# A change to a kernel

A Trainium2 kernel in Tile for eight cores. Each change is traced through the code before it is run; then its result is given, and at the end why.

## The inputs

From the reference program:

~~~python
D_MODEL = 2048
BATCH = 1
SEQ = 256
DEPTH = 1
CHUNK = 64
Q_BLOCK = 128
ATTN_WIDTH = D_MODEL // 2
ATTN_HEAD_DIM = 128
ATTN_HEADS = ATTN_WIDTH // ATTN_HEAD_DIM
CONV_CH = D_MODEL // 4
DW_CONV_LEN = 31
LRU_WIDTH = D_MODEL // 4
LRU_BLOCKS = 4
LRU_BLOCK_DIM = LRU_WIDTH // LRU_BLOCKS
LRU_CONV_LEN = 4
LRU_C = 8.0
MIX_WIDTH = ATTN_WIDTH + CONV_CH + LRU_WIDTH
IN_COLS = 3 * ATTN_WIDTH + 2 * CONV_CH + 2 * LRU_WIDTH
SPLITS = [ATTN_WIDTH, 2 * ATTN_WIDTH, 3 * ATTN_WIDTH,
          3 * ATTN_WIDTH + CONV_CH, 3 * ATTN_WIDTH + 2 * CONV_CH,
          3 * ATTN_WIDTH + 2 * CONV_CH + LRU_WIDTH]
D_FF = -(-8 * D_MODEL // (3 * 256)) * 256
EPS = 1e-6
kernel_name = "hybrid_stickbreak_conformer_rglru_block"
_first_inputs = setup_float32
_narrow_inputs = setup_float32
~~~

The reference program's inputs, by name, type and shape, before any split over the cores:

~~~text
x: bfloat16 [1, 256, 2048]
w_in: bfloat16 [1, 2048, 5120]
w_out: bfloat16 [1, 2048, 2048]
g_pre_mix: bfloat16 [1, 2048]
g_post_mix: bfloat16 [1, 2048]
g_pre_ffn: bfloat16 [1, 2048]
g_post_ffn: bfloat16 [1, 2048]
g_attn_grp: bfloat16 [1, 1024]
g_conv_grp: bfloat16 [1, 512]
g_lru_grp: bfloat16 [1, 512]
dw_conv_w: bfloat16 [1, 31, 512]
dw_conv_b: bfloat16 [1, 512]
conv_ln_g: bfloat16 [1, 512]
conv_ln_b: bfloat16 [1, 512]
lru_conv_w: bfloat16 [1, 4, 512]
lru_conv_b: bfloat16 [1, 512]
lru_w_a: bfloat16 [1, 4, 128, 128]
lru_b_a: bfloat16 [1, 512]
lru_w_i: bfloat16 [1, 4, 128, 128]
lru_b_i: bfloat16 [1, 512]
lru_lambda: bfloat16 [1, 512]
w_gate: bfloat16 [1, 2048, 5632]
w_up: bfloat16 [1, 2048, 5632]
w_down: bfloat16 [1, 5632, 2048]
~~~

## The kernel

This version passes the check below.

~~~python
import contextlib
import numpy as np
import ml_dtypes
import concourse.bass as bass
from concourse import mybir
BF = mybir.dt.bfloat16
F32 = mybir.dt.float32
AF = mybir.ActivationFunctionType
OP = mybir.AluOpType
ET = mybir.EngineType
AX = mybir.AxisListType
CORES = ("core_a", "core_b", "hbm")
ALL = [list(range(8))]
EPS = 1e-6
def input_shard_spec():
    return {
        "w_gate": (None, None, CORES),
        "w_up": (None, None, CORES),
        "w_down": (None, CORES, None),
        "w_out": (None, None, CORES),
    }
def _consts():
    p = np.arange(128)
    negtri = -(p[:, None] >= p[None, :]).astype(np.float32)
    negmask = np.where(p[:, None] >= p[None, :], -1e30, 0.0)
    early = np.concatenate([negtri, negmask, 0 * negmask, negmask], axis=1)
    big = np.zeros((128, 136))
    big[p, (p % 16) * 8 + 7] = 1.0
    esel = np.zeros((128, 128))
    for cb in range(8):
        esel[cb, :] = (p % 8 == cb)
    late = np.concatenate([esel, big], axis=1)
    return early.astype(ml_dtypes.bfloat16), late.astype(ml_dtypes.bfloat16)
def _consts32():
    p = np.arange(128)
    grp = (p[:, None] // 8 == p[None, :] // 8).astype(np.float32)
    selc = np.zeros((16, 256), np.float32)
    selc[0:8:2, 0:128] = 1.0 / 512
    selc[1:8:2, 128:256] = 1.0 / 512
    return grp, selc
def kernel(tc, ins, outs):
    nc = tc.nc
    V, S, G, PE = nc.vector, nc.scalar, nc.gpsimd, nc.tensor
    x = ins["x"]
    out = outs[0]
    iddram = nc.inline_tensor(np.eye(128).astype(ml_dtypes.bfloat16), name="kc_id")
    c_early, c_late = _consts()
    c_grp, c_selc = _consts32()
    edram = nc.inline_tensor(c_early, name="kc_early")
    ldram = nc.inline_tensor(c_late, name="kc_late")
    gdram = nc.inline_tensor(c_grp, name="kc_grp")
    sdram = nc.inline_tensor(c_selc, name="kc_selc")
    rdram = nc.inline_tensor(np.repeat((np.arange(8) >= 4).astype(np.float32)[:, None], 128, 1), name="kc_role")
    def after(d, *earlier):
        for e in earlier:
            tc.add_manual_dep(d.ins, e.ins.name,
                              mybir.DependencyInfo(mybir.DependencyClass.Sync, mybir.DependencyReason.DATA), reason="dma order")
        return d
    with tc.sbuf_pool(name="per", bufs=1) as per, tc.psum_pool(name="misc", bufs=1) as misc, \
            tc.manual_schedule(engines={ET.PE, ET.Activation, ET.DVE, ET.SP}):
        def T(shape, dt, name):
            return per.tile(shape, dt, name=name)
        def MM(shape, dt, name):
            return misc.tile(shape, dt, name=name, tag="mm", bufs=2)
        def small(name, w=1, dt=F32):
            return T([128, w], dt, name)
        early = contextlib.ExitStack()
        e1 = early.enter_context(tc.sbuf_pool(name="e1", bufs=1))
        def E1(shape, dt, name):
            return e1.tile(shape, dt, name=name)
        S.preload_act_table_set("natural_log_exp_and_others")
        zt = T([128, 512], BF, "zt")
        V.memset(zt[:], 0.0)
        ones32_t = T([128, 128], F32, "ones32")
        V.memset(ones32_t[:], 1.0)
        ones32 = ones32_t[:]
        negones32_t = E1([128, 128], F32, "negones32")
        V.memset(negones32_t[:], -1.0)
        ones_t = T([128, 128], BF, "ones")
        V.memset(ones_t[:], 1.0)
        ones = ones_t[:]
        onehot = T([128, 2, 2], BF, "onehot")
        V.memset(onehot[:], 0.0)
        V.memset(onehot[:, 0, 0:1], 1.0)
        V.memset(onehot[:, 1, 1:2], 1.0)
        xa = [(T, E1)[h]([128, 2048], BF, f"xa{h}") for h in range(2)]
        xd = []
        ident_t = T([128, 128], BF, "ident")
        ident = ident_t[:]
        prm = T([16, 128], BF, "prm")
        prt = T([36, 128], BF, "prt")
        prb = T([27, 128], BF, "prb")
        for c in range(2):
            for h in range(2):
                xd.append(nc.sync.dma_start(out=xa[h][:, c * 1024:(c + 1) * 1024], in_=x[0, h * 128:(h + 1) * 128, c * 1024:(c + 1) * 1024]))
        nc.scalar.dma_start(out=ident, in_=iddram[:, :])
        nc.scalar.dma_start(out=prm[:], in_=ins["g_pre_mix"][0].rearrange("(k p) -> k p", p=128))
        pid = nc.partition_id()
        blk = pid & 3
        flag = T([128, 1], F32, "flag")
        nc.scalar.dma_start(out=flag[:], in_=rdram[bass.ds(pid, 1), :].rearrange("a (p b) -> (a p) b", b=1))
        nc.scalar.dma_start(out=prt[0:31, :], in_=ins["dw_conv_w"][0, :, bass.ds(blk * 128, 128)])
        nc.scalar.dma_start(out=prt[31:35, :], in_=ins["lru_conv_w"][0, :, bass.ds(blk * 128, 128)])
        nc.scalar.dma_start(out=prt[35:36, :], in_=ins["lru_lambda"][:, bass.ds(blk * 128, 128)])
        col512 = ["g_conv_grp", "g_lru_grp", "dw_conv_b", "lru_conv_b", "conv_ln_g", "conv_ln_b", "lru_b_a", "lru_b_i"]
        for i, n in ((2, "dw_conv_b"), (3, "lru_conv_b"), (6, "lru_b_a"), (7, "lru_b_i")):
            G.dma_start(out=prb[1 + i:2 + i, :], in_=ins[n][:, bass.ds(blk * 128, 128)])
        G.dma_start(out=prb[11:27, :], in_=ins["g_pre_ffn"][0].rearrange("(k p) -> k p", p=128))
        for i, n in ((4, "conv_ln_g"), (5, "conv_ln_b"), (0, "g_conv_grp"), (1, "g_lru_grp")):
            G.dma_start(out=prb[1 + i:2 + i, :], in_=ins[n][:, bass.ds(blk * 128, 128)])
        G.dma_start(out=prb[0:1, :], in_=ins["g_attn_grp"][:, bass.ds(pid * 128, 128)])
        G.dma_start(out=prb[9:11, :], in_=ins["g_pre_ffn"][0, bass.ds(pid * 256, 256)].rearrange("(k p) -> k p", p=128))
        wai = T([128, 2, 128], BF, "wai")
        cbe = E1([128, 512], BF, "cbe")
        cbl = T([128, 264], BF, "cbl")
        grp_t = T([128, 128], F32, "grp")
        selc = T([16, 256], F32, "selc")
        grp = grp_t[:]
        negtri, mask3 = cbe[:, 0:128], cbe[:, 128:512]
        esel, big = cbl[:, 0:128], cbl[:, 128:264]
        win = E1([128, 16, 640], BF, "win")
        wi = ins["w_in"]
        ca = 3072 + (pid & 4) * 256 + blk * 128
        cols = [ca, ca + 512, pid * 128, 1024 + pid * 128, 2048 + pid * 128]
        wind = []
        for n, (i, k0, k1) in enumerate(((0, 0, 8), (1, 0, 8), (0, 8, 16), (1, 8, 16), (2, 0, 8), (2, 8, 16), (3, 0, 16), (4, 0, 16))):
            d = nc.sync.dma_start(out=win[:, k0:k1, i * 128:(i + 1) * 128],
                                  in_=wi[0, k0 * 128:k1 * 128, bass.ds(cols[i], 128)].rearrange("(k p) c -> p k c", p=128))
            if n:
                after(d, xd[2] if n == 1 else xd[3] if n == 2 else wind[n - 3])
            if n == 6:
                nc.sync.dma_start(out=wai[:, 0, :], in_=ins["lru_w_a"][0, bass.ds(blk, 1)].rearrange("n i o -> (n i) o"))
                nc.sync.dma_start(out=wai[:, 1, :], in_=ins["lru_w_i"][0, bass.ds(blk, 1)].rearrange("n i o -> (n i) o"))
                nc.sync.dma_start(out=cbe[:], in_=edram[:, :])
                nc.sync.dma_start(out=selc[:], in_=sdram[:, :])
            wind.append(d)
        epst = small("epst")
        V.memset(epst[:], EPS)
        def rs(dst, src, n):
            S.activation(dst, src, AF.Ln, scale=1.0 / n, bias=epst[:])
            S.activation(dst, dst, AF.Exp, scale=-0.5)
        lnrow = T([2, 256], F32, "lnrow")
        lnall = T([16, 256], F32, "lnall")
        payf = [T([128, 130], F32, f"pay{h}") for h in range(2)]
        pay = [t[:].bitcast(BF) for t in payf]
        rcvf = [T([128, 8, 130], F32, f"rcv{h}") for h in range(2)]
        rcv = [t[:].bitcast(BF) for t in rcvf]
        pay2f = [T([128, 131], F32, f"pay2{h}") for h in range(2)]
        pay2 = [t[:].bitcast(BF) for t in pay2f]
        rcv2f = [T([128, 8, 131], F32, f"rcv2{h}") for h in range(2)]
        rcv2 = [t[:].bitcast(BF) for t in rcv2f]
        pay3f = [T([128, 129], F32, f"pay3{h}") for h in range(2)]
        pay3 = [t[:].bitcast(BF) for t in pay3f]
        own3f = [T([128, 129], F32, f"own3{h}") for h in range(2)]
        own3 = [t[:].bitcast(BF) for t in own3f]
        PW = ((1024, 1024), (1024, 768, 256))
        srow = [T([1, 128], F32, f"srow{h}") for h in range(2)]
        srall = [T([128, 128], F32, f"srall{h}") for h in range(2)]
        for t in srall:
            G.memset(t[:], 0.0)
        fall = [T([128, 8, 256], BF, f"fall{h}") for h in range(2)]
        def xchg(stream, items):
            with tc.collective(replica_groups=ALL, shared_outs=[o for o, _, _ in items], sems=len(items), stream=stream) as cc:
                todo = []
                for sem, (o, i, kw) in zip(cc.sems, items):
                    inc = cc.remote_dma_broadcast_einops(o, i, remote_sem=sem, **kw)
                    todo.append((sem, inc, o))
                for sem, inc, o in todo:
                    cc.wait_inc(sem, inc, acquire=[o])
        uT = E1([128, 16, 256], BF, "uT")
        xgT = T([128, 16, 256], BF, "xgT")
        ss = small("ss", 2)
        rx = small("rx", 2)
        prmT = T([128, 16], F32, "prmT")
        prtT = T([128, 36], F32, "prtT")
        prbT = T([128, 27], F32, "prbT")
        wo = T([128, 16, 256], BF, "wo")
        xcol = [E1([128, 256], BF, f"xcol{h}") for h in range(2)]
        xown = [T([128, 256], BF, f"xown{h}") for h in range(2)]
        gpm = T([128, 256], BF, "gpm")
        gpf = T([128, 256], BF, "gpf")
        wgu = T([128, 16, 1408], BF, "wgu")
        wd = T([128, 6, 2048], BF, "wd")
        G.memset(wd[64:128, 5, :], 0.0)
        wq = []
        def wload(d, *gate):
            after(d, *([wq[-3]] if len(wq) >= 3 else []), *gate)
            wq.append(d)
        def wgu_piece(i, *gate):
            q, g = divmod(i, 2)
            wload(nc.sync.dma_start(out=wgu[:, 2 * q:2 * q + 2, g * 704:(g + 1) * 704],
                                    in_=ins[("w_gate", "w_up")[g]][0, q * 256:(q + 1) * 256].rearrange("(k p) c -> p k c", p=128)), *gate)
        with early, tc.psum_pool(name="ps1", bufs=1) as ps1:
            flb = ps1.tile([128, 512], F32, name="flb", tag="flb", bufs=1)
            def fill(n):
                for _ in range(n):
                    PE.matmul(flb[:], lhsT=zt[:, 0:128], rhs=zt[:], start=True, stop=True)
            fill(5)
            def ptr_(dst, src, n):
                pp = MM([128, n], BF, "pp")
                PE.transpose(pp[:], src[:], ident[0:n, 0:n])
                V.tensor_copy(dst[:], pp[:])
            def xtr(h, o):
                tp = ps1.tile([128, 8, 128], BF, name="tp", tag="tr", bufs=2)
                for k in range(8):
                    PE.transpose(tp[:, k, :], xa[h][:, (o * 8 + k) * 128:(o * 8 + k + 1) * 128], ident)
                return tp
            def xev(dst, tp, h, o, gT, g0, act):
                if act:
                    for k in range(8):
                        S.activation(dst[:, o * 8 + k, h * 128:(h + 1) * 128], tp[:, k, :], AF.Copy, scale=gT[:, g0 + o * 8 + k:g0 + o * 8 + k + 1])
                else:
                    V.tensor_tensor(dst[:, o * 8:o * 8 + 8, h * 128:(h + 1) * 128], tp[:],
                                    gT[:, g0 + o * 8:g0 + o * 8 + 8].unsqueeze(2).to_broadcast([128, 8, 128]), OP.mult)
            sqj = fall[1][:].rearrange("p a b -> p (a b)")
            ss4 = small("ss4", 4)
            flm, nfl, nfl2 = small("flm"), small("nfl"), small("nfl2")
            for c in range(2):
                for h in range(2):
                    cs = slice(c * 1024, (c + 1) * 1024)
                    S.activation(sqj[:, cs], xa[h][:, cs], AF.Square, accum_out=ss4[:, 2 * c + h:2 * c + h + 1])
            def proj(i, ks=range(16), p=None):
                if p is None:
                    p = ps1.tile([128, 256], F32, name="pj", tag="pj", bufs=2)
                for k in ks:
                    PE.matmul(p[:], lhsT=win[:, k, i * 128:(i + 1) * 128], rhs=uT[:, k, :], start=(k == 0), stop=(k == 15))
                return p
            tps = xtr(0, 0)
            ptr_(prmT, prm, 16)
            xev(uT, tps, 0, 0, prmT, 0, False)
            xev(uT, xtr(1, 0), 1, 0, prmT, 0, False)
            fill(2)
            V.tensor_scalar(flm[:], flag[:], 0.5, 0.5, OP.mult, OP.add)
            V.tensor_scalar(nfl[:], flag[:], -1.0, 1.0, OP.mult, OP.add)
            V.tensor_scalar(nfl2[:], flag[:], -0.5, 0.5, OP.mult, OP.add)
            xev(uT, xtr(0, 1), 0, 1, prmT, 0, False)
            fill(1)
            tps = xtr(1, 1)
            pa = proj(0, range(0, 8))
            pb = proj(1, range(0, 8))
            xev(uT, tps, 1, 1, prmT, 0, False)
            V.tensor_tensor(ss[:], ss4[:, 0:2], ss4[:, 2:4], OP.add)
            rs(rx[:], ss[:], 2048)
            ptr_(prtT, prt, 36)
            la1, la2, cl = small("la1"), small("la2"), small("cl")
            S.activation(la1[:], prtT[:, 35:36], AF.Abs)
            S.activation(la1[:], la1[:], AF.Exp, scale=-1.0)
            S.activation(la1[:], la1[:], AF.Ln, bias=1.0)
            S.preload_act_table_set("exp_and_others")
            pa = proj(0, range(8, 16), pa)
            taps = small("taps", 31)
            dgx = E1([128, 2, 128], F32, "dgx")
            V.tensor_scalar(taps[:], prtT[:, 0:31], nfl[:], None, OP.mult)
            V.scalar_tensor_tensor(taps[:, 27:31], prtT[:, 31:35], flag[:], taps[:, 27:31], OP.mult, OP.add)
            for h in range(2):
                V.tensor_scalar(dgx[:, h, :], ident, rx[:, h:h + 1], None, OP.mult)
            diag = E1([128, 31, 128], BF, "diag")
            def mkdiag(a, b, eng=V):
                for k in range(a, b):
                    eng.tensor_scalar(diag[:, k, :], ident, taps[:, k:k + 1], None, OP.mult)
            ident32 = E1([128, 128], F32, "ident32")
            mkdiag(24, 31, G)
            mkdiag(0, 8)
            prb_ = MM([128, 256], F32, "prb_")
            PE.matmul(prb_[:], lhsT=ones32, rhs=dgx[:].rearrange("p h t -> p (h t)"), start=True, stop=True)
            pb = proj(1, range(8, 16), pb)
            rb = E1([128, 256], F32, "rb")
            V.tensor_copy(rb[:], prb_[:])
            aT = E1([128, 256], F32, "aT")
            V.scalar_tensor_tensor(aT[:], pa[:], flm[:], rb[:], OP.mult, OP.mult)
            mkdiag(8, 10)
            def col(i):
                return prbT[:, i:i + 1]
            upad = E1([128, 286], BF, "upad")
            V.memset(upad[:, 0:30], 0.0)
            bT = E1([128, 256], F32, "bT")
            sg = E1([128, 256], F32, "sg")
            b2 = E1([128, 256], F32, "b2")
            V.tensor_tensor(bT[:], pb[:], rb[:], OP.mult)
            S.activation(sg[:], bT[:], AF.Tanh, scale=nfl2[:])
            S.activation(b2[:], bT[:], AF.Square)
            xt00 = xtr(0, 0)
            mkdiag(10, 12)
            V.scalar_tensor_tensor(upad[:, 30:286], sg[:], 1.0, aT[:], OP.add, OP.mult)
            mkdiag(12, 24)
            pc = ps1.tile([128, 256], F32, name="pc", tag="pj", bufs=2)
            pq = proj(2, range(0, 8))
            def conv(a, b):
                for k in range(a, b):
                    PE.matmul(pc[:], lhsT=diag[:, k, :], rhs=upad[:, k:k + 256], start=(k == 0), stop=(k == 30))
            conv(0, 6)
            ptr_(prbT, prb, 27)
            conv(6, 31)
            def pick(a, b, name, w=1):
                t = small(name + "t", w)
                r = small(name, w)
                V.tensor_scalar(t[:], a, nfl[:], None, OP.mult)
                V.scalar_tensor_tensor(r[:], b, flag[:], t[:], OP.mult, OP.add)
                return r
            G.tensor_scalar(b2[:], b2[:], 0.044715, 1.0, OP.mult, OP.add)
            G.tensor_tensor(b2[:], b2[:], bT[:], OP.mult)
            xev(xgT, xt00, 0, 0, prbT, 11, True)
            S.activation(b2[:], b2[:], AF.Tanh, scale=0.7978845608028654)
            fl4 = small("fl4")
            V.tensor_scalar(fl4[:], flag[:], 0.25, None, OP.mult)
            G.tensor_scalar(b2[:], b2[:], 1.0, fl4[:], OP.add, OP.mult)
            G.tensor_tensor(b2[:], b2[:], bT[:], OP.mult)
            negtri32 = E1([128, 128], F32, "negtri32")
            G.tensor_copy(negtri32[:], negtri)
            G.tensor_copy(ident32[:], ident)
            cbias = pick(col(3), col(4), "cbias")
            nba = small("nba", 2)
            V.tensor_scalar(nba[:], prbT[:, 7:9], 0.5, None, OP.mult)
            V.tensor_scalar(la2[:], prtT[:, 35:36], -1.0, 0.0, OP.mult, OP.max)
            V.tensor_tensor(la2[:], la2[:], la1[:], OP.add)
            V.tensor_scalar(cl[:], la2[:], -4.0, None, OP.mult)
            nlb, m80b, tiny = small("nlb"), small("m80b"), small("tiny")
            V.memset(tiny[:], 1e-18)
            V.tensor_scalar(nlb[:], col(6), -1.0, None, OP.mult)
            V.tensor_scalar(m80b[:], col(6), -1.0, -42.0, OP.mult, OP.add)
            pq = proj(2, range(8, 13), pq)
            y12 = E1([128, 2, 256], BF, "y12")
            y1 = E1([128, 256], F32, "y1")
            V.tensor_scalar(y12[:, 0, :], pc[:], cbias[:], None, OP.add)
            S.activation(y12[:, 1, :], y12[:, 0, :], AF.Square)
            V.tensor_scalar(y1[:], pc[:], cbias[:], None, OP.add)
            pln = MM([2, 256], F32, "pln")
            PE.matmul(pln[:], lhsT=onehot[:, 0, :], rhs=y12[:, 0, :], start=True, stop=False)
            pg = MM([128, 2, 256], F32, "pg")
            PE.matmul(pg[:, 0, :], lhsT=wai[:, 0, :], rhs=y12[:, 0, :], start=True, stop=True)
            PE.matmul(pln[:], lhsT=onehot[:, 1, :], rhs=y12[:, 1, :], start=False, stop=True)
            PE.matmul(pg[:, 1, :], lhsT=wai[:, 1, :], rhs=y12[:, 0, :], start=True, stop=True)
            def wo_piece(q, *gate):
                wload(nc.sync.dma_start(out=wo[:, 4 * q:4 * q + 4, :], in_=ins["w_out"][0, q * 512:(q + 1) * 512].rearrange("(k p) c -> p k c", p=128)), *gate)
            for q in range(2):
                wo_piece(q, wind[5 + q])
            lnc = V.tensor_copy(lnrow[:], pln[:])
            xchg("ln", [(lnall[:], lnrow[:], dict(repeat="R p f -> S (R p) f"))])
            for q in range(2, 4):
                wo_piece(q, lnc)
            nc.sync.dma_start(out=gpm[:], in_=ins["g_post_mix"][:, bass.ds(pid * 256, 256)].to_broadcast([128, 256]))
            for h in range(2):
                nc.sync.dma_start(out=xcol[h][:], in_=x[0, h * 128:(h + 1) * 128, bass.ds(pid * 256, 256)])
            for i in range(6):
                wgu_piece(i)
            pq = proj(2, range(13, 16), pq)
            rr = E1([128, 2, 256], F32, "rr")
            for g in range(2):
                S.activation(rr[:, g, :], pg[:, g, :], AF.Tanh, scale=0.5, bias=nba[:, g:g + 1])
            la = E1([128, 256], F32, "la")
            V.tensor_scalar(la[:], rr[:, 0, :], cl[:], cl[:], OP.mult, OP.add)
            av = E1([128, 256], F32, "av")
            th = E1([128, 256], F32, "th")
            a2 = E1([128, 256], F32, "a2")
            S.activation(th[:], la[:], AF.Tanh)
            S.preload_act_table_set("natural_log_exp_and_others")
            G.tensor_scalar(rr[:, 1, :], rr[:, 1, :], 1.0, None, OP.add)
            G.tensor_tensor(rr[:, 1, :], rr[:, 1, :], y1[:], OP.mult)
            qT = E1([128, 256], BF, "qT")
            V.tensor_tensor(qT[:], pq[:], rb[:], OP.mult)
            gaux = pick(col(1), col(2), "gaux")
            pk = proj(3, range(0, 6))
            pbc = [MM([128, 256], F32, f"pbc{g}") for g in range(2)]
            for g in range(2):
                PE.matmul(pbc[g][:], lhsT=selc[:, g * 128:(g + 1) * 128], rhs=lnall[:], start=True, stop=True)
            pk = proj(3, range(6, 16), pk)
            msq = E1([128, 256], F32, "msq")
            ec = E1([128, 256], F32, "ec")
            var = E1([128, 256], F32, "var")
            yc = E1([128, 256], F32, "yc")
            S.activation(msq[:], pbc[0][:], AF.Square)
            S.activation(a2[:], la[:], AF.Exp, scale=2.0)
            V.tensor_tensor(var[:], pbc[1][:], msq[:], OP.subtract)
            S.activation(av[:], la[:], AF.Exp)
            V.tensor_tensor(yc[:], y1[:], pbc[0][:], OP.subtract)
            V.tensor_scalar(var[:], var[:], 0.0, None, OP.max)
            S.activation(var[:], var[:], AF.Ln, bias=epst[:])
            V.scalar_tensor_tensor(a2[:], a2[:], 1.0, th[:], OP.add, OP.mult)
            S.activation(var[:], var[:], AF.Exp, scale=-0.5)
            S.activation(a2[:], a2[:], AF.Ln, scale=-1.0, bias=tiny[:])
            S.activation(a2[:], a2[:], AF.Exp, scale=0.5)
            kT = E1([128, 256], BF, "kT")
            V.scalar_tensor_tensor(kT[:], pk[:], 128.0 ** -0.5, rb[:], OP.mult, OP.mult)
            V.tensor_tensor(yc[:], yc[:], var[:], OP.mult)
            pv = [ps1.tile([128, 128], F32, name=f"pv{h}", tag="pj", bufs=2) for h in range(2)]
            vv = [E1([128, 128], BF, f"vv{h}") for h in range(2)]
            def vproj(h, ks=range(16)):
                for k in ks:
                    PE.matmul(pv[h][:], lhsT=uT[:, k, h * 128:(h + 1) * 128], rhs=win[:, k, 512:640], start=(k == 0), stop=(k == 15))
            def vevict(h):
                S.activation(vv[h][:], pv[h][:], AF.Copy, scale=rx[:, h:h + 1])
            z0 = ps1.tile([128, 128], F32, name="z0", tag="tr", bufs=2)
            z1 = ps1.tile([128, 256], F32, name="z1", tag="z", bufs=1)
            ab = [E1([128, w], F32, f"ab{w}") for w in (128, 256)]
            sp = [E1([128, w], F32, f"sp{w}") for w in (128, 256)]
            wT = [E1([128, w], BF, f"wT{w}") for w in (128, 256)]
            zr = (z0[:], z1[:])
            def acc(o, lhsT, rhs):
                PE.matmul(o, lhsT=lhsT, rhs=rhs, start=False, stop=True, skip_group_check=True)
            PE.matmul(z0[:], lhsT=ident, rhs=mask3[:, 0:128], start=True, stop=True)
            PE.matmul(z1[:], lhsT=ident, rhs=mask3[:, 128:384], start=True, stop=True)
            vproj(0, range(0, 6))
            acc(z0[:], kT[:, 0:128], qT[:, 0:128])
            acc(z1[:, 0:128], kT[:, 0:128], qT[:, 128:256])
            acc(z1[:, 128:256], kT[:, 128:256], qT[:, 128:256])
            vproj(0, range(6, 16))
            for h in range(2):
                V.tensor_scalar(ab[h][:], zr[h], 40.0, None, OP.min)
                if h == 0:
                    V.tensor_scalar(ec[:], yc[:], col(5), m80b[:], OP.mult, OP.max)
            S.activation(ab[0][:], ab[0][:], AF.Exp)
            S.activation(ab[0][:], ab[0][:], AF.Ln, bias=1.0)
            S.activation(ec[:], ec[:], AF.Exp, scale=-1.0, bias=nlb[:])
            S.activation(ab[1][:], ab[1][:], AF.Exp)
            S.activation(ec[:], ec[:], AF.Ln, bias=1.0)
            vproj(1, range(0, 16))
            V.tensor_tensor(a2[:], a2[:], rr[:, 1, :], OP.mult)
            hs = E1([128, 256], F32, "hs")
            yl = E1([128, 256], F32, "yl")
            HS = (slice(0, 128), slice(128, 256))
            V.tensor_tensor(sp[0][:], zr[0], ab[0][:], OP.max)
            acc(zr[0], negtri32[:], sp[0][:])
            S.activation(wT[0][:], zr[0], AF.Exp)
            S.activation(ab[1][:], ab[1][:], AF.Ln, bias=1.0)
            vevict(0)
            S.activation(ec[:], ec[:], AF.Exp, scale=-1.0)
            vevict(1)
            fill(3)
            V.tensor_tensor_scan(hs[:], av[:], a2[:], 0.0, OP.mult, OP.add)
            G.tensor_tensor(yl[:, HS[1]], hs[:, HS[1]], b2[:, HS[1]], OP.mult)
            V.tensor_scalar(yc[:], yc[:], col(5), col(6), OP.mult, OP.add)
            V.tensor_tensor(sp[1][:], zr[1], ab[1][:], OP.max)
            V.tensor_tensor(yl[:, HS[0]], hs[:, HS[0]], b2[:, HS[0]], OP.mult)
            V.tensor_tensor(yc[:], yc[:], ec[:], OP.mult)
            py = [ps1.tile([128, 128], F32, name=f"py{h}", tag=("pj", "tr")[h], bufs=2) for h in range(2)]
            PE.matmul(py[0][:], lhsT=vv[0][:], rhs=wT[0][:], start=True, stop=True)
            acc(zr[1], negtri32[:], sp[1][:])
            acc(z1[:, 0:128], negones32_t[:], sp[1][:, 128:256])
            sqa = E1([128, 256], BF, "sqa")
            sqx = E1([128, 256], BF, "sqx")
            payd = []
            for h in range(2):
                V.scalar_tensor_tensor(yc[:, HS[h]], yc[:, HS[h]], nfl[:], yl[:, HS[h]], OP.mult, OP.add)
                S.activation(sqa[:, HS[h]], py[h][:], AF.Square)
                S.activation(sqx[:, HS[h]], yc[:, HS[h]], AF.Square)
                V.tensor_scalar(pay[h][:, 128:256], yc[:, HS[h]], gaux[:], None, OP.mult)
                V.tensor_scalar(pay[h][:, 0:128], py[h][:], col(0), None, OP.mult)
                pst = MM([128, 2], F32, "pst")
                for c, sq in enumerate((sqa, sqx)):
                    PE.matmul(pst[:, c:c + 1], lhsT=sq[:, HS[h]], rhs=ones[:, 0:1], start=True, stop=True)
                if h == 0:
                    S.activation(wT[1][:], zr[1], AF.Exp)
                    PE.matmul(py[1][:], lhsT=vv[0][:], rhs=wT[1][:, 0:128], start=True, stop=False)
                    PE.matmul(py[1][:], lhsT=vv[1][:], rhs=wT[1][:, 128:256], start=False, stop=True)
                    fill(2)
                payd.append(V.tensor_copy(pay[h][:, 256:260].bitcast(F32), pst[:]))
                xchg(f"e2{h}", [(rcvf[h][:], payf[h][:], dict(repeat="R p f -> S p R f"))])
            for i in range(6, 9):
                wgu_piece(i, payd[1])
            for d, i_ in ((xown[0][:], x[0, bass.ds(pid * 16, 16), :].rearrange("t (c f) -> (t c) f", f=256)),
                          (xown[1][:], x[0, bass.ds(pid * 16 + 128, 16), :].rearrange("t (c f) -> (t c) f", f=256)),
                          (cbl[:], ldram[:, :]), (grp, gdram[:, :])):
                nc.sync.dma_start(out=d, in_=i_)
            gsrc = ins["g_post_ffn"][0].rearrange("(c f) -> c f", f=256)
            nc.sync.dma_start(out=gpf[:], in_=bass.AP(gsrc.tensor, gsrc.offset, [[0, 16], [256, 8], [1, 256]]))
            xt01 = xtr(0, 1)
            xt10 = xtr(1, 0)
            def xev1(tp, ks, h, o):
                for k in ks:
                    S.activation(xgT[:, 8 * o + k, h * 128:(h + 1) * 128], tp[:, k, :], AF.Copy, scale=col(11 + 8 * o + k))
            xev(xgT, xt01, 0, 1, prbT, 11, False)
            xev1(xt10, range(0, 4), 1, 0)
            fill(3)
            pos, sts_, p2d = [], [], []
            def oproj(h, part=(0, 1, 2)):
                if 0 in part:
                    poa = ps1.tile([128, 256], F32, name="poa", tag="pj", bufs=2)
                    if h == 0:
                        pox = [ps1.tile([128, 256], F32, name=f"pox{g}", tag=("z", "flb")[g], bufs=1)[:] for g in range(2)]
                    else:
                        pt = ps1.tile([128, 2, 256], F32, name="poxb", tag="z", bufs=1)
                        pox = [pt[:, g, :] for g in range(2)]
                    pos.append((poa, pox))
                poa, pox = pos[h]
                for g in part:
                    if g == 0:
                        for r in range(8):
                            PE.matmul(poa[:], lhsT=rcv[h][:, r, 0:128], rhs=wo[:, r, :], start=(r == 0), stop=(r == 7))
                    else:
                        for r in range(4):
                            PE.matmul(pox[g - 1], lhsT=rcv[h][:, 4 * (g - 1) + r, 128:256], rhs=wo[:, 4 + 4 * g + r, :], start=(r == 0), stop=(r == 3))
            def ostat(h):
                st = E1([128, 3], F32, f"st{h}")
                sview = rcv[h][:, :, 256:260].bitcast(F32)
                V.tensor_reduce(st[:, 0:1], sview[:, :, 0], AX.X, OP.add)
                V.tensor_reduce(st[:, 1:3], sview[:, :, 1].rearrange("p (g r) -> p g r", g=2), AX.X, OP.add)
                V.tensor_scalar(st[:, 0:1], st[:, 0:1], 0.5, None, OP.mult)
                sts_.append(st)
            def ostat2(h):
                rs(sts_[h][:], sts_[h][:], 512)
            def omix(h):
                poa, pox = pos[h]
                st = sts_[h]
                y = (aT, bT)[h]
                S.activation(y[:], poa[:], AF.Copy, scale=st[:, 0:1])
                if h == 0:
                    ostat2(1)
                else:
                    xev1(xt10, range(4, 8), 1, 0)
                    xev1(xt11, range(0, 3), 1, 1)
                V.scalar_tensor_tensor(y[:], pox[0], st[:, 1:2], y[:], OP.mult, OP.add)
                V.scalar_tensor_tensor(y[:], pox[1], st[:, 2:3], y[:], OP.mult, OP.add)
                V.tensor_tensor(pay3[h][:, 0:256], y[:], gpm[:], OP.mult)
            def osend(h):
                y = (aT, bT)[h]
                s1 = E1([128, 1], F32, f"s1{h}")
                jy = E1([128, 256], BF, f"jy{h}")
                jz = E1([128, 256], BF, f"jz{h}")
                yg = pay3[h][:, 0:256]
                S.activation(jy[:], y[:], AF.Square, accum_out=s1[:])
                S.activation(jy[:], yg, AF.Square, accum_out=pay2f[h][:, 130:131])
                tp2 = MM([128, 2, 128], BF, "tp2")
                for c in range(2):
                    PE.transpose(tp2[:, c, :], yg[:, c * 128:(c + 1) * 128], ident)
                prow = MM([1, 128], F32, "prow")
                PE.matmul(prow[:], lhsT=s1[:], rhs=ident32[:], start=True, stop=True)
                V.scalar_tensor_tensor(jz[:], yg, 2.0, xcol[h][:], OP.mult, OP.mult, accum_out=pay2f[h][:, 129:130])
                for c in range(2):
                    V.tensor_scalar(pay2[h][:, c * 128:(c + 1) * 128], tp2[:, c, :], col(9 + c), None, OP.mult)
                if h:
                    vmul(0, 0, 2)
                V.tensor_copy(srow[h][:], prow[:])
                if h:
                    vadd(0, 0, 2)
                V.tensor_copy(pay3f[h][:, 128:129], s1[:])
                p2d.append(V.tensor_copy(pay2f[h][:, 128:129], s1[:]))
                xchg(f"e3{h}", [(srall[h][0:8, :], srow[h][:], dict(repeat="R p f -> S (R p) f")),
                                (rcv2f[h][:], pay2f[h][:], dict(repeat="R p f -> S p R f")),
                                (own3f[h][:], pay3f[h][:], dict(rearrange="R (S t) f -> S (t R) f"))])
            lnr = [T([128, 128], F32, f"lnr{h}") for h in range(2)]
            r1b = [T([128, 128], BF, f"r1b{h}") for h in range(2)]
            def rowsum(h):
                pr = MM([128, 128], F32, "pr")
                PE.matmul(pr[:], lhsT=ones32, rhs=srall[h][:], start=True, stop=True)
                S.activation(lnr[h][:], pr[:], AF.Ln, scale=1.0 / 2048, bias=epst[:])
                S.activation(r1b[h][:], lnr[h][:], AF.Exp, scale=-0.5)
            v = [xa[0][:].rearrange("p (c t) -> p c t", t=128)]
            r2 = [small(f"r2{h}") for h in range(2)]
            r1 = [small(f"r1{h}") for h in range(2)]
            vst = [small(f"st2{h}", 3) for h in range(2)]
            def vmul(h, a, n):
                src = rcv2[h][:, a // 2:(a + n) // 2, 0:256].rearrange("p r (c t) -> p r c t", c=2)
                V.tensor_tensor(v[h][:, a:a + n, :].rearrange("p (r c) t -> p r c t", c=2), src,
                                r1b[h][:].unsqueeze(1).unsqueeze(1).to_broadcast([128, n // 2, 2, 128]), OP.mult)
            def vadd(h, a, n):
                vs = v[h][:, a:a + n, :]
                V.tensor_tensor(vs, vs, xgT[:, a:a + n, h * 128:(h + 1) * 128], OP.add)
            def vrest(h):
                st = vst[h]
                cks = ((2, 2), (4, 4), (8, 4), (12, 4))
                vmul(h, *cks[0])
                V.tensor_reduce(st[:], rcv2[h][:, :, 256:262].bitcast(F32).rearrange("p r s -> p s r"), AX.X, OP.add)
                rs(r1[h][:], st[:, 0:1], 2048)
                for i in range(4):
                    if i < 3:
                        vmul(h, *cks[i + 1])
                    vadd(h, *cks[i])
                V.tensor_scalar(r2[h][:], st[:, 2:3], r1[h][:], st[:, 1:2], OP.mult, OP.add)
                V.tensor_scalar(r2[h][:], r2[h][:], r1[h][:], ss[:, h:h + 1], OP.mult, OP.add)
                rs(r2[h][:], r2[h][:], 2048)
            ostat(0)
            ostat2(0)
            oproj(0)
            ostat(1)
            omix(0)
            oproj(1, (0, 1))
            osend(0)
            oproj(1, (2,))
            xt11 = xtr(1, 1)
            flb = ps1.tile([128, 512], F32, name="flb2", tag="pj", bufs=2)
            fill(1)
            omix(1)
            rowsum(0)
            fill(2)
            osend(1)
            vrest(0)
            xev1(xt11, range(3, 8), 1, 1)
            for i in range(9, 11):
                wgu_piece(i, p2d[0])
            for i in range(11, 16):
                wgu_piece(i, p2d[1])
            for n in range(4):
                wload(nc.sync.dma_start(out=wd[:, 0:5, n * 512:(n + 1) * 512],
                                        in_=ins["w_down"][0, 0:640, n * 512:(n + 1) * 512].rearrange("(k p) c -> p k c", p=128)))
            wload(nc.sync.dma_start(out=wd[0:64, 5, :], in_=ins["w_down"][0, 640:704, :]))
        with tc.sbuf_pool(name="e2", bufs=1) as e2:
            def E2(shape, dt, name):
                return e2.tile(shape, dt, name=name)
            pd = [[E2([128, w], BF, f"pd{h}{w}{i}") for i, w in enumerate(ws)] for h, ws in enumerate(PW)]
            rd = [[E2([128, w], BF, f"rd{h}{w}{i}") for i, w in enumerate(ws)] for h, ws in enumerate(PW)]
            fin = [E2([128, 256], BF, f"fin{h}") for h in range(2)]
            f = [E2([128, 768], BF, f"f{h}") for h in range(2)]
            v.append(E2([128, 16, 128], BF, "v1")[:])
            hown = [E2([128, 256], F32, f"hown{h}") for h in range(2)]
            with tc.psum_pool(name="ps2", bufs=1, reuse_waits="tile") as ps2:
                for h in range(2):
                    G.memset(f[h][:, 704:768], 0.0)
                def warm():
                    for _ in range(2):
                        PE.matmul(pf[1][2][:], lhsT=zt[:, 0:128], rhs=zt[:], start=True, stop=True)
                def ownsum(h):
                    so = small(f"so{h}")
                    V.tensor_copy(so[:], own3[h][:, 256:258].bitcast(F32))
                    return so
                def ownres(h, so):
                    ps_own = MM([128, 1], F32, "ps_own")
                    PE.matmul(ps_own[:], lhsT=grp, rhs=so[:], start=True, stop=True)
                    ro = small(f"ro{h}")
                    rs(ro[:], ps_own[:], 2048)
                    V.scalar_tensor_tensor(hown[h][:], own3[h][:, 0:256], ro[:], xown[h][:], OP.mult, OP.add)
                BW = ((0, 256), (256, 512), (512, 704))
                def bank(i, name):
                    return ps2.tile([128, 512], F32, name=name, tag=f"b{i}", bufs=1)
                BK = ((0, 3, 5), (1, 2, 4))
                bk = [bank(i, f"pf{i}") for i in range(6)]
                pf = [[bk[i] for i in b] for b in BK]
                def up(h, k, js=(0, 1, 2)):
                    wk = wgu[:, k, :].rearrange("p (g c) -> p g c", g=2)
                    for j in js:
                        c0, c1 = BW[j]
                        PE.matmul(pf[h][j][:, 0:2 * (c1 - c0)].rearrange("p (g c) -> p g c", g=2), lhsT=v[h][:, k, :], rhs=wk[:, :, c0:c1], start=(k == 0), stop=(k == 15))
                sl = [E2([128, 704], F32, f"sl{h}") for h in range(2)]
                def act(h, js=(0, 1, 2)):
                    for j in js:
                        c0, c1 = BW[j]
                        w = c1 - c0
                        S.activation(sl[h][:, c0:c1], pf[h][j][:, 0:w], AF.Silu, scale=r2[h][:])
                        V.scalar_tensor_tensor(f[h][:, c0:c1], pf[h][j][:, w:2 * w], r2[h][:], sl[h][:, c0:c1], OP.mult, OP.mult)
                warm()
                for k in range(16):
                    up(0, k)
                    if k == 3:
                        rowsum(1)
                        vmul(1, 0, 2)
                        vadd(1, 0, 2)
                        vrest(1)
                    if k == 10:
                        sos = [ownsum(h) for h in range(2)]
                    if k == 12:
                        for h in range(2):
                            ownres(h, sos[h])
                        S.preload_act_table_set("silu_and_others")
                act(0)
                fT = [E2([128, 6, 128], BF, f"fT{h}") for h in range(2)]
                def ftr(h, part):
                    cs = ((0, 1, 2, 3), (4, 5))[part]
                    ptf = MM([128, len(cs), 128], BF, f"ptf{part}")
                    for c in cs:
                        PE.transpose(ptf[:, c - cs[0], :], f[h][:, c * 128:c * 128 + 128], ident)
                    V.tensor_copy(fT[h][:, cs[0]:cs[-1] + 1, :], ptf[:])
                PCS = (((0, 4), (4, 8)), ((0, 4), (4, 7), (7, 8)))
                def down(h, n, between=None):
                    pdn = bank(BK[0][(4 * h + n) % 3], "pdn")
                    for c in range(6):
                        if c == 3 and between:
                            between()
                        PE.matmul(pdn[:], lhsT=fT[h][:, c, :], rhs=wd[:, c, n * 512:(n + 1) * 512], start=(c == 0), stop=(c == 5))
                    return pdn
                def last(h):
                    for i in range(2):
                        pdn = bank(BK[0][(4 * h + 3 + i) % 3], "pdn")
                        c0 = 1536 + 256 * i
                        for c in range(6):
                            PE.matmul(pdn[:, 0:256], lhsT=fT[h][:, c, :], rhs=wd[:, c, c0:c0 + 256], start=(c == 0), stop=(c == 5))
                        if i == 0:
                            V.tensor_copy(pd[h][1][:, 512:768], pdn[:, 0:256])
                        else:
                            done = S.activation(pd[h][2][:], pdn[:, 0:256], AF.Copy)
                        psend(h, 1 + i)
                    return done
                def psend(h, i):
                    xchg(f"d{h}{i}", [(rd[h][i][:], pd[h][i][:], dict(rearrange="R (S t) f -> S (R t) f"))])
                def dsend(h, n, pdn):
                    for i, (b0, b1) in enumerate(PCS[h]):
                        if b0 <= 2 * n < b1:
                            o = pd[h][i][:, (2 * n - b0) * 256:(2 * n - b0 + 2) * 256]
                            if n % 2:
                                S.activation(o, pdn[:], AF.Copy)
                            else:
                                V.tensor_copy(o, pdn[:])
                            if 2 * n + 2 == b1:
                                psend(h, i)
                pz = [bank(BK[1][1 + h], f"pz{h}") for h in range(2)]
                def gsum(h, i):
                    b0, b1 = PCS[h][i]
                    for c in range(b0, b1):
                        PE.matmul(pz[h][:, 0:256], lhsT=big[:, 7 - c:135 - c], rhs=rd[h][i][:, (c - b0) * 256:(c - b0 + 1) * 256], start=(c == 0), stop=(c == 7))
                osum = {}
                FQ = (((0, 128),), ((0, 32), (32, 64), (64, 96), (96, 128)))
                def fin_a(h):
                    jo = E2([128, 256], BF, f"jo{h}")
                    so = small(f"sz{h}")
                    S.activation(jo[:], pz[h][:, 0:256], AF.Square, accum_out=so[:])
                    o1 = E2([128, 256], F32, f"o1{h}")
                    V.tensor_tensor(o1[:], pz[h][:, 0:256], gpf[:], OP.mult)
                    osum[h] = so, o1
                def fin_b(h):
                    so, o1 = osum[h]
                    pso = MM([128, 1], F32, "pso")
                    PE.matmul(pso[:], lhsT=grp, rhs=so[:], start=True, stop=True)
                    ro = small(f"rz{h}")
                    rs(ro[:], pso[:], 2048)
                    V.scalar_tensor_tensor(fin[h][:], o1[:], ro[:], hown[h][:], OP.mult, OP.add)
                    for q0, q1 in FQ[h]:
                        xchg(f"f{h}{q0}", [(fall[h][q0:q1], fin[h][q0:q1], dict(repeat="R p f -> S p R f"))])
                def store(h, *gate):
                    ov = out[0, h * 128:(h + 1) * 128, :].rearrange("(r t) (c f) -> (t c) r f", r=8, c=8)
                    for q0, q1 in FQ[h]:
                        after(nc.sync.dma_start(out=ov[q0:q1], in_=fall[h][q0:q1]), *gate)
                for k in range(6):
                    up(1, k)
                for i in range(2):
                    ftr(0, i)
                for n, k in ((0, 6), (1, 8), (2, 10)):
                    up(1, k)
                    up(1, k + 1)
                    dsend(0, n, down(0, n))
                for j in range(3):
                    for k in range(12, 16):
                        up(1, k, (j,))
                    act(1, (j,))
                S.preload_act_table_set("natural_log_exp_and_others")
                dsend(0, 3, down(0, 3, lambda: ftr(1, 0)))
                ftr(1, 1)
                dsend(1, 0, down(1, 0))
                gsum(0, 0)
                gsum(0, 1)
                fin_a(0)
                dsend(1, 1, down(1, 1, lambda: fin_b(0)))
                dsend(1, 2, down(1, 2))
                done = last(1)
                store(0, done)
                for i in range(3):
                    gsum(1, i)
                fin_a(1)
                fin_b(1)
                store(1)
~~~

## The check

Each version is built for the chip and then run in the instruction-level simulator with its race detector on. The run must end, and the outputs must be finite and agree with the reference within bounds. A version can fail by a data race, a semaphore race, a deadlock, NaN or inf, wrong values, a read of memory that it has not written, or a refusal by the build. The simulator fills memory that was never written with NaN and refuses most reads of bytes that still belong to an earlier tile. Tile gives a tile its slot at its first write; tiles of one tag take their slots in the order in which the code first writes them, while other ready work may be reordered; a deadlock over slots is found when the kernel is built.

## Change 1, to the kernel above

~~~diff
--- before.py
+++ after.py
@@ -196,6 +196,10 @@
                 for _ in range(n):
                     PE.matmul(flb[:], lhsT=zt[:, 0:128], rhs=zt[:], start=True, stop=True)
             fill(5)
+            for j in range(4):
+                PE.matmul(flb[32 * j:32 * j + 32, 0:256], lhsT=zt[:, 0:32], rhs=zt[:, 0:256], start=True, stop=True, tile_position=(0, 32 * j))
+            for j in range(2):
+                PE.matmul(flb[:, 0:256], lhsT=zt[64 * j:64 * j + 64, 0:128], rhs=zt[64 * j:64 * j + 64, 0:256], start=True, stop=True, tile_position=(64 * j, 0))
             def ptr_(dst, src, n):
                 pp = MM([128, n], BF, "pp")
                 PE.transpose(pp[:], src[:], ident[0:n, 0:n])
~~~

### Trace

1. The single hunk, placed after `fill(5)` and before `def ptr_`, adds six TensorE matmuls.
 - The first loop, j = 0..3, writes `flb[32 * j:32 * j + 32, 0:256]` from `zt[:, 0:32]` and `zt[:, 0:256]` with `tile_position=(0, 32 * j)`.
 - The second loop, j = 0..1, writes `flb[:, 0:256]` from `zt[64 * j:64 * j + 64, ...]` with `tile_position=(64 * j, 0)`.
 - It touches only the `flb` tile (tag "flb", bufs=1) in PSUM and reads `zt`. It adds no tag, semaphore, pool or DMA.

2. Who writes the operands? `zt = T([128, 512], BF, "zt")` is filled by `V.memset(zt[:], 0.0)` over all 128 partitions and 512 columns. The five matmuls of `fill(5)` read it before the new ones, so the wait on the memset is already needed there. Every new slice lies inside [128, 512], and nothing unwritten is read.

3. Is the output within one bank? `flb` is [128, 512] F32, which is 2048 bytes per partition and exactly one bank. Columns 0:256 are its first 1024 bytes. The slot is held from `fill(5)`, the first write, so the new writes neither allocate nor move it.

4. First loop, shapes by hand. The operands have 128 contraction rows in `zt[:, 0:32]`, since the partition slice is the full `:`; the stationary has 32 columns, so M=32. For j=0 the output is partitions 0:32 at position (0, 0); j=1 gives 32:64 at (0, 32); j=3 gives 96:128 at (0, 96). Both operands start at partition 0, matching row 0, and each output start equals its column position, which is the match the Trainium skill asks for in its TensorE page. These are four column tiles, each with all 128 rows.

5. Can those four column tiles clash in one bank? Each writes a different 32-partition quadrant of the `flb` bank: 0, 1, 2, 3. The Trainium skill's PSUM page says that different column tiles may access the same bank at the same time on disjoint partitions. Their row range is the same for all four, so there is no pair of different row tiles here. This loop closes on disjoint quadrants.

6. Second loop, shapes by hand. For j=0 the stationary is `zt[0:64, 0:128]` and the moving operand is `zt[0:64, 0:256]`, so K=64, M=128, N=256 at (0, 0). For j=1 both start at partition 64, with K=64 at (64, 0). The row position agrees with the operand start and the column position 0 with the output start at partition 0. Moving width 256 is at most 512. As operands both are legal, so a refusal on position or shape is not indicated.

7. What do the two write? Both write `flb[:, 0:256]`: the same bank, all four quadrants, the same 256 fp32 columns. One runs in array rows 0..63, the other in rows 64..127. They are two different row tiles of one tiling mode, issued back to back with no instruction between them.

8. Does anything order them? Both are on TensorE under the manual schedule, so they are issued in program order. No semaphore wait is written between them, and Tile gives two TensorE instructions queue order only. That suffices within one row tile, but not for writes to one bank and quadrant from different row tiles of one tiling mode, which run in separate parts of the array. The PSUM page of the Trainium skill says that different row tiles cannot access one bank at once, that software must synchronise them, and that overlapping writes of this kind were measured to raise `PSUM_COLLISION`, with 4 or more fp32 columns per matmul. Here there are 256 columns. The engine's in-order start and end does not separate them in time, because concurrent tiles start only a few ns apart.

9. Would the values matter? `zt` is zero and no line copies or reads `flb`, so nothing wrong or NaN reaches the output. Both use `start=True`, so no accumulation depends on the has_written bits either. The fault is the access itself.

10. Neighbours. Before the second loop stands the j=3 column tile; after it comes `xtr(0, 0)`, a full-array transpose into the "tr" tag, which is another bank. Later `fill(2)` rewrites all of `flb` with full-array matmuls from row 0. No wait was removed, and one engine alone uses the tile, so no slot cycle or semaphore fault arises.

11. Weighing. The column tiles close on disjoint quadrants; operands, bounds and initialisation close. The row-tile pair writes one bank and the same bytes with no wait between, on every schedule. The forecast is a PSUM bank conflict reported as a race; the remaining doubt is whether the check models concurrency between row tiles.

Verdict before the run: it fails with a data race (chance of passing: 17 in 100).

### Result

The version failed with a data race.

~~~text
concourse.bass_interp.WorkerRaceCondition: Worker process crashed during simulation: 1 (exit code 1), 2 (exit code 1), 3 (exit code 1), 4 (exit code 1), 5 (exit code 1), 6 (exit code 1), 7 (exit code 1), 8 (exit code 1)
Worker 1 raised bass_rust.PsumBankConflict: PSUM bank conflict (core 0): PE WRITE(flb_215) and the earlier PE WRITE(flb_215) both use PSUM bank 2, partitions 0-31, and nothing orders them: the earlier instruction is PE instruction #20 and engine PE is only synchronized with PE instructions through #0. PSUM collision: two Tensor Engine matmuls from different row tiles (stationary operands at SBUF partitions 0 and 64, tiling mode 64x128) write the same PSUM bank quadrant (partitions 0-127 and 0-127) without ordering. The PE array runs different row tiles of one tiling mode concurrently; on trn2  [cut]
Prior Instruction I-225 :  PE Matmult out=[dt.float32@flb_215_set:[[512, 128], [1, 256]]] in=[dt.bfloat16@zt_106_set:[[512, 64], [1, 256]], dt.bfloat16@zt_106_set:[[512, 64], [1, 128]]] start_tensor_calc=True stop_tensor_calc=True tile_size=(64, 128) tile_position=(0, 0) ldweights=False  layer=timed_kernel
Current Instruction I-226 :  PE Matmult out=[dt.float32@flb_215_set:[[512, 128], [1, 256]]] in=[dt.bfloat16@zt_106_set+32768:[[512, 64], [1, 256]], dt.bfloat16@zt_106_set+32768:[[512, 64], [1, 128]]] start_tensor_calc=True stop_tensor_calc=True tile_size=(64, 128) tile_position=(64, 0) ldweights=False  layer=timed_kernel
Prior Instruction Traceback:
File "kernel.py", line 202, in kernel
PE.matmul(flb[:, 0:256], lhsT=zt[64 * j:64 * j + 64, 0:128], rhs=zt[64 * j:64 * j + 64, 0:256], start=True, stop=True, tile_position=(64 * j, 0))
~~~

## Trying a fix

Steps 7 and 8 found it: I-225 at `tile_position=(0, 0)` and I-226 at (64, 0), mode 64x128, both write `flb_215`, PSUM bank 2, partitions 0-127, unordered. The second row tile needs its own bank; tag "z" already owns one, idle here.

~~~diff
--- before.py
+++ after.py
@@ -199,6 +199,7 @@
             for j in range(4):
                 PE.matmul(flb[32 * j:32 * j + 32, 0:256], lhsT=zt[:, 0:32], rhs=zt[:, 0:256], start=True, stop=True, tile_position=(0, 32 * j))
+            wz = ps1.tile([128, 256], F32, name="wz", tag="z", bufs=1)
             for j in range(2):
-                PE.matmul(flb[:, 0:256], lhsT=zt[64 * j:64 * j + 64, 0:128], rhs=zt[64 * j:64 * j + 64, 0:256], start=True, stop=True, tile_position=(64 * j, 0))
+                PE.matmul((flb, wz)[j][:, 0:256], lhsT=zt[64 * j:64 * j + 64, 0:128], rhs=zt[64 * j:64 * j + 64, 0:256], start=True, stop=True, tile_position=(64 * j, 0))
             def ptr_(dst, src, n):
                 pp = MM([128, n], BF, "pp")
~~~

The two row tiles now write different banks. PSUM stays at eight banks: two for "mm", one for "flb", two each for "tr" and "pj", one for "z". `z1` takes the "z" slot only much later, after many waits of PE on evictions, and `wz` has no reader to hold it. The new risk is the full-array write of `z1` after a row tile at 64, or an objection to a tile never read; `flb` shows the latter is accepted. Chance of passing: 92 in 100.

The patched version passed the check.

The run confirms that a second bank closes the conflict and that building and later use of tag "z" stand; the patched version was not run on a chip. The patch cures the fault: all six matmuls remain and no wait is added between the row tiles. It gives up only the second row tile's target, `flb`. A tile of the "mm", "tr" or "pj" tag, unused before this point, was another place for it; no run tested one.

## Why change 1 failed

Two matmuls from different row tiles of one tiling mode may not write one PSUM bank and quadrant without a wait or an explicit drain between them, and TensorE queue order is neither. The rule is on the PSUM page named in step 8 and in the message. Before the change, every printed TensorE operand started at partition 0, so no two different row tiles existed.

A chip would be harmed too: that page measured such a pair raising error 1004 at 4 or more fp32 columns. These matmuls were not run on a chip. Since no printed line reads `flb`, the harm there is the error status, not a wrong output.

The trace in hindsight. Steps 7 and 8 decided it, and both hold. The page also gives silently wrong sums at 1-2 columns, a case that does not apply here. The first result settles step 11's doubt: the check does model row tiles running concurrently. It blames no column-tile pair, and the patched version passes with all four column tiles in place, which agrees with step 5. Step 6 is borne out as well: the same operands and tile positions pass once the outputs lie in two banks.

To carry over. When added matmuls start their operands at different partitions with row tile positions, check whether two of them in one tiling mode write the same PSUM bank and quadrant with no wait or explicit drain between; TensorE program order does not order different row tiles of one tiling mode. Giving each row tile its own PSUM tile removes the conflict.
